# Per-feature-tile start of the first product after each pre-norm, with the PSUM banks of the norm broadcasts chosen by a function

A Trainium2 kernel in raw Bass, reviewed for correctness before it was run.

## The reference

~~~python
import math
import jax
import jax.numpy as jnp
from jax import lax
import numpy as np
D_MODEL = 1024
BATCH = 1
SEQ = 1024
DEPTH = 2
DEC_BATCH = 8
DEC_SEQ = 4
PAST_LEN = 2048
PAGE_SIZE = 128
N_EVEN = (DEPTH + 1) // 2
N_ODD = DEPTH // 2
CONV_CH = D_MODEL // 2
CONV_W = 3
DA_HEADS = 4
DA_DIM = D_MODEL // (4 * DA_HEADS)
DA_WIDTH = 2 * DA_HEADS * DA_DIM
IN0 = 3 * CONV_CH + 3 * DA_WIDTH
ML_HEADS = 4
ML_DIM = D_MODEL // ML_HEADS
ML_CHUNK = 64
IN1 = 4 * D_MODEL + 2 * ML_HEADS
D_FF = -(-8 * D_MODEL // (3 * 256)) * 256
Q_BLOCK = 128
EPS = 1e-6
kernel_name = "hybrid_conv_diffattn_mlstm_decode_step"
def rmsnorm(x, g):
    xf = x.astype(jnp.float32)
    y = xf * lax.rsqrt(jnp.mean(xf * xf, axis=-1, keepdims=True) + EPS)
    return (y * g.astype(jnp.float32)).astype(x.dtype)
def swiglu(x, w_gu, w_down):
    gate, up = jnp.split(x @ w_gu, 2, axis=-1)
    return (jax.nn.silu(gate) * up) @ w_down
def lambda_init(layer):
    return 0.8 - 0.6 * math.exp(-0.3 * layer)
def short_conv(u, conv_w, buf):
    s = u.shape[1]
    ext = jnp.concatenate([buf.astype(u.dtype), u], axis=1)
    y = ext[:, 0:s] * conv_w[0]
    for j in range(1, CONV_W):
        y = y + ext[:, j:j + s] * conv_w[j]
    return y, ext[:, s:]
def diff_attend(q, k, v, mask, lam):
    s = jnp.einsum('bqhcd,bkhcd->bhcqk', q, k).astype(jnp.float32) * (DA_DIM ** -0.5)
    s = jnp.where(mask, s, -jnp.inf)
    p = jax.nn.softmax(s, axis=-1)
    w = p[:, :, 0] - lam * p[:, :, 1]
    return jnp.einsum('bhqk,bkhe->bqhe', w.astype(v.dtype), v)
def mixer_conv_diffattn(u, conv_buf, past_k, past_v, w_in, conv_w, lam_vec, subln_g, w_out, lam_init):
    b, s, _ = u.shape
    proj = u @ w_in
    gate_b, gate_c, xin, q, k, v = jnp.split(
        proj, [CONV_CH, 2 * CONV_CH, 3 * CONV_CH, 3 * CONV_CH + DA_WIDTH, 3 * CONV_CH + 2 * DA_WIDTH], axis=-1)
    conv_y, conv_new = short_conv(gate_c * xin, conv_w, conv_buf)
    y_conv = gate_b * conv_y
    lf = lam_vec.astype(jnp.float32)
    lam = jnp.exp(jnp.sum(lf[0] * lf[1])) - jnp.exp(jnp.sum(lf[2] * lf[3])) + lam_init
    q = q.reshape(b, s, DA_HEADS, 2, DA_DIM)
    k_rows = k.reshape(b, s, DA_HEADS, 2 * DA_DIM)
    v_rows = v.reshape(b, s, DA_HEADS, 2 * DA_DIM)
    if past_k is None:
        keys = k_rows.reshape(b, s, DA_HEADS, 2, DA_DIM)
        n_blk = s // Q_BLOCK
        q_blocks = jnp.moveaxis(q.reshape(b, n_blk, Q_BLOCK, DA_HEADS, 2, DA_DIM), 1, 0)
        k_pos = jnp.arange(s)
        def one_block(args):
            q_blk, i = args
            q_pos = i * Q_BLOCK + jnp.arange(Q_BLOCK)
            return diff_attend(q_blk, keys, v_rows, k_pos[None, :] <= q_pos[:, None], lam)
        attn = lax.map(one_block, (q_blocks, jnp.arange(n_blk)))
        attn = jnp.moveaxis(attn, 0, 1).reshape(b, s, DA_HEADS, 2 * DA_DIM)
    else:
        p = past_k.shape[1]
        keys = jnp.concatenate([past_k.astype(k_rows.dtype), k_rows], axis=1).reshape(b, p + s, DA_HEADS, 2, DA_DIM)
        vals = jnp.concatenate([past_v.astype(v_rows.dtype), v_rows], axis=1)
        mask = jnp.arange(p + s)[None, :] <= (p + jnp.arange(s))[:, None]
        attn = diff_attend(q, keys, vals, mask, lam)
    attn = rmsnorm(attn, subln_g) * (1.0 - lam_init)
    mixed = jnp.concatenate([y_conv, attn.reshape(b, s, DA_WIDTH)], axis=-1) @ w_out
    return mixed, k_rows, v_rows, conv_new
def mlstm_chunkwise(q, k, v, log_i, log_f, c0, n0, m0):
    b, s, h, dh = q.shape
    L = ML_CHUNK if s % ML_CHUNK == 0 else s
    nc = s // L
    def chunks(a):
        a = a.reshape((b, nc, L, h) + a.shape[3:])
        return jnp.moveaxis(jnp.moveaxis(a, 1, 0), 3, 2)
    tri = jnp.tril(jnp.ones((L, L), dtype=bool))
    def step(carry, xs):
        c, n, m = carry
        qi, ki, vi, li, lf = xs
        bc = jnp.cumsum(lf, axis=-1)
        mt = bc + jnp.maximum(m[..., None], lax.cummax(li - bc, axis=2))
        log_d = bc[..., :, None] - bc[..., None, :] + li[..., None, :] - mt[..., :, None]
        dmat = jnp.exp(jnp.where(tri, log_d, -jnp.inf))
        inter = jnp.exp(bc + m[..., None] - mt)
        sqk = jnp.einsum('bhtd,bhsd->bhts', qi, ki) * dmat
        num = inter[..., None] * jnp.einsum('bhtd,bhde->bhte', qi, c) + jnp.einsum('bhts,bhse->bhte', sqk, vi)
        den = inter * jnp.einsum('bhtd,bhd->bht', qi, n) + jnp.sum(sqk, axis=-1)
        h_til = num / jnp.maximum(jnp.abs(den), jnp.exp(-mt))[..., None]
        m_end = mt[..., -1]
        w_end = jnp.exp(bc[..., -1:] - bc + li - m_end[..., None])
        decay = jnp.exp(bc[..., -1] + m - m_end)
        wk = w_end[..., None] * ki
        c_new = decay[..., None, None] * c + jnp.einsum('bhsd,bhse->bhde', wk, vi)
        n_new = decay[..., None] * n + jnp.sum(wk, axis=2)
        return (c_new, n_new, m_end), h_til
    (c, n, m), hs = lax.scan(step, (c0, n0, m0), (chunks(q), chunks(k), chunks(v), chunks(log_i), chunks(log_f)))
    hs = jnp.transpose(hs, (1, 0, 3, 2, 4)).reshape(b, s, h, dh)
    return hs, c, n, m
def mixer_mlstm(u, c0, n0, m0, w_in, b_if, mh_g, w_out):
    b, s, _ = u.shape
    proj = u @ w_in
    q, k, v, o, gates = jnp.split(proj, [D_MODEL, 2 * D_MODEL, 3 * D_MODEL, 4 * D_MODEL], axis=-1)
    gates = gates.astype(jnp.float32) + b_if.astype(jnp.float32)
    log_i = gates[..., :ML_HEADS]
    log_f = jax.nn.log_sigmoid(gates[..., ML_HEADS:])
    def heads(a):
        return a.astype(jnp.float32).reshape(b, s, ML_HEADS, ML_DIM)
    h_til, c, n, m = mlstm_chunkwise(heads(q), heads(k) * (ML_DIM ** -0.5), heads(v), log_i, log_f,
                                     c0.astype(jnp.float32), n0.astype(jnp.float32), m0.astype(jnp.float32))
    hcell = jax.nn.sigmoid(heads(o)) * h_til
    hc = hcell - jnp.mean(hcell, axis=-1, keepdims=True)
    hn = hc * lax.rsqrt(jnp.mean(hc * hc, axis=-1, keepdims=True) + EPS)
    hn = hn.reshape(b, s, D_MODEL) * mh_g.astype(jnp.float32)
    return hn.astype(u.dtype) @ w_out, c, n, m
def trunk(x, state_conv, cache_k, cache_v, page_table, state_C, state_n, state_m, norms,
          w_in0, conv_w0, lam0, subln_g0, w_out0, w_in1, b_if1, mh_g1, w_out1, w_gu, w_down):
    h = x
    ks, vs, convs, cs, ns, ms = [], [], [], [], [], []
    for layer in range(DEPTH):
        j = layer // 2
        g = norms[layer]
        u = rmsnorm(h, g[0])
        if layer % 2 == 0:
            if cache_k is None:
                past_k = None
                past_v = None
            else:
                nb = page_table.shape[0]
                past_k = cache_k[j, page_table].reshape(nb, -1, DA_HEADS, 2 * DA_DIM)
                past_v = cache_v[j, page_table].reshape(nb, -1, DA_HEADS, 2 * DA_DIM)
            mix, k_rows, v_rows, conv_new = mixer_conv_diffattn(
                u, state_conv[j], past_k, past_v, w_in0[j], conv_w0[j], lam0[j], subln_g0[j], w_out0[j],
                lambda_init(layer))
            ks.append(k_rows)
            vs.append(v_rows)
            convs.append(conv_new)
        else:
            mix, c, n, m = mixer_mlstm(u, state_C[j], state_n[j], state_m[j], w_in1[j], b_if1[j], mh_g1[j], w_out1[j])
            cs.append(c)
            ns.append(n)
            ms.append(m)
        h = h + rmsnorm(mix, g[1])
        h = h + rmsnorm(swiglu(rmsnorm(h, g[2]), w_gu[layer], w_down[layer]), g[3])
    return h, jnp.stack(ks), jnp.stack(vs), jnp.stack(convs), jnp.stack(cs), jnp.stack(ns), jnp.stack(ms)
def setup_inputs(seed: int = 0) -> dict:
    key = jax.random.key(seed)
    ks = jax.random.split(key, 24)
    n_pages = PAST_LEN // PAGE_SIZE
    n_used = DEC_BATCH * n_pages
    n_phys = n_used + n_used // 4
    def nrm(k, shape, scale):
        return jax.random.normal(k, shape, jnp.float32) * scale
    return {
        'x_prompt': nrm(ks[0], (BATCH, SEQ, D_MODEL), 1.0),
        'x_sample': nrm(ks[1], (DEC_BATCH, DEC_SEQ, D_MODEL), 1.0),
        'cache_k': nrm(ks[2], (N_EVEN, n_phys, PAGE_SIZE, DA_HEADS, 2 * DA_DIM), 1.0),
        'cache_v': nrm(ks[3], (N_EVEN, n_phys, PAGE_SIZE, DA_HEADS, 2 * DA_DIM), 1.0),
        'state_conv': nrm(ks[4], (N_EVEN, DEC_BATCH, CONV_W - 1, CONV_CH), 1.0),
        'state_C': nrm(ks[5], (N_ODD, DEC_BATCH, ML_HEADS, ML_DIM, ML_DIM), ML_DIM ** -0.5),
        'state_n': nrm(ks[6], (N_ODD, DEC_BATCH, ML_HEADS, ML_DIM), 1.0),
        'state_m': nrm(ks[7], (N_ODD, DEC_BATCH, ML_HEADS), 1.0),
        'page_table': jax.random.permutation(ks[8], n_phys)[:n_used].reshape(DEC_BATCH, n_pages).astype(jnp.int32),
        'norms': 1.0 + nrm(ks[9], (DEPTH, 4, D_MODEL), 0.05),
        'w_in0': nrm(ks[10], (N_EVEN, D_MODEL, IN0), D_MODEL ** -0.5),
        'conv_w0': nrm(ks[11], (N_EVEN, CONV_W, CONV_CH), CONV_W ** -0.5),
        'lam0': nrm(ks[12], (N_EVEN, 4, DA_DIM), 0.1),
        'subln_g0': 1.0 + nrm(ks[13], (N_EVEN, 2 * DA_DIM), 0.05),
        'w_out0': nrm(ks[14], (N_EVEN, D_MODEL, D_MODEL), D_MODEL ** -0.5),
        'w_in1': nrm(ks[15], (N_ODD, D_MODEL, IN1), D_MODEL ** -0.5),
        'b_if1': jnp.concatenate([nrm(ks[16], (N_ODD, ML_HEADS), 0.1),
                                  3.0 + nrm(ks[17], (N_ODD, ML_HEADS), 0.1)], axis=-1),
        'mh_g1': 1.0 + nrm(ks[18], (N_ODD, D_MODEL), 0.05),
        'w_out1': nrm(ks[19], (N_ODD, D_MODEL, D_MODEL), D_MODEL ** -0.5),
        'w_gu': nrm(ks[20], (DEPTH, D_MODEL, 2 * D_FF), D_MODEL ** -0.5),
        'w_down': nrm(ks[21], (DEPTH, D_FF, D_MODEL), D_FF ** -0.5),
    }
def reference(x_prompt, x_sample, cache_k, cache_v, state_conv, state_C, state_n, state_m, page_table,
              norms, w_in0, conv_w0, lam0, subln_g0, w_out0, w_in1, b_if1, mh_g1, w_out1, w_gu, w_down):
    bp = x_prompt.shape[0]
    conv0 = jnp.zeros((N_EVEN, bp, CONV_W - 1, CONV_CH), x_prompt.dtype)
    c0 = jnp.zeros((N_ODD, bp, ML_HEADS, ML_DIM, ML_DIM), jnp.float32)
    n0 = jnp.zeros((N_ODD, bp, ML_HEADS, ML_DIM), jnp.float32)
    m0 = jnp.zeros((N_ODD, bp, ML_HEADS), jnp.float32)
    y_prompt, k_p, v_p, conv_p, c_p, n_p, m_p = trunk(
        x_prompt, conv0, None, None, None, c0, n0, m0, norms,
        w_in0, conv_w0, lam0, subln_g0, w_out0, w_in1, b_if1, mh_g1, w_out1, w_gu, w_down)
    y_sample, k_s, v_s, conv_s, c_s, n_s, m_s = trunk(
        x_sample, state_conv, cache_k, cache_v, page_table, state_C, state_n, state_m, norms,
        w_in0, conv_w0, lam0, subln_g0, w_out0, w_in1, b_if1, mh_g1, w_out1, w_gu, w_down)
    return (y_prompt, y_sample, k_p, v_p, conv_p, c_p, n_p, m_p, k_s, v_s, conv_s, c_s, n_s, m_s)
_drawn_inputs = setup_inputs
def setup_inputs(seed=0):
    import zlib
    import numpy as np
    out = dict(_drawn_inputs(seed))
    spreads = {}
    factors = {}
    for name, (base, spread) in spreads.items():
        noise = np.random.default_rng([zlib.crc32(name.encode()), seed]).standard_normal(out[name].shape)
        drawn = base * np.exp(spread * noise) if base else spread * noise
        out[name] = jnp.asarray(drawn.astype(out[name].dtype))
    for name, factor in factors.items():
        out[name] = (out[name] * factor).astype(out[name].dtype)
    return out
~~~

## The kernel before

This version passed the check below.

Parts that the change does not touch are left out, as marked.

~~~python
import math
from contextlib import ExitStack
import concourse.bass as bass
from concourse import mybir
F32 = mybir.dt.float32
F16 = mybir.dt.float16
I32 = mybir.dt.int32
ALU = mybir.AluOpType
ACT = mybir.ActivationFunctionType
AX = mybir.AxisListType
ds = bass.ds
P = 128
D = 1024
KD = D // P
SEQ = 1024
NB, NS = 8, 4
TS = NB * NS
T = SEQ + TS
GW = T // 3
NTT = SEQ // P + 1
CH = D // 2
HEADS = 4
HC = CH // P
PAGE = 128
NPG = 16
DFF = 2816
KF = 11
WS = 64.0
EPS = 1e-6
LAM_INIT = 0.8 - 0.6 * math.exp(0.0)
BIG = 1e30
MLD = 256
SCALE_DA = 64 ** -0.5
RING = 8
# ... lines 35 to 51 left out
def build(nc, x_p, x_s, cache_k, cache_v, state_conv, state_C, state_n, state_m, page_table, norms, w_in0,
# ... lines 53 to 55 left out
    with ctx:
        def sb(name, shape, dt=F32):
            return ctx.enter_context(nc.sbuf_tensor(name, shape, dt))
        def sem(name):
            return ctx.enter_context(nc.semaphore(name))
# ... lines 61 to 76 left out
        ps = ctx.enter_context(nc.psum_tensor("ps", [P, 8, 512], F32))
        GN = lambda layer, which: (layer * 4 + which) * KD
        GM, GS, GC = 64, 72, 73
        def rows(a, n):
            return arena[:, a:a + n, :]
        def half(region, tiles):
            return region.rearrange("p a t -> p (a t)").bitcast(F16).rearrange(
                "p (l k t) -> p l k t", l=2, k=tiles)
        def group(bank):
            return ps[:, bank:bank + 3, 0:GW]
        def flat(bank, n):
            return ps[:, bank:bank + -(-n // 512), :].rearrange("p b w -> p (b w)")[:, 0:n]
        def alone(eng):
# ... lines 90 to 121 left out
        u_hi = sem("u_hi")
        u_ready = sem("u_ready")
        hid_hi = sem("hid_hi")
        hid_ready = sem("hid_ready")
# ... lines 126 to 129 left out
        outs = [0]
        def over_pairs(eng, n, body, chain=None, per=0):
            if n > 2:
                with eng.Fori(0, n // 2 - 1) as i:
                    if chain:
                        chain.enter(i, per)
                    body(i, 0, False)
                    body(i, 1, False)
                if chain:
                    chain.leave(n // 2 - 1)
            body(n // 2 - 1, 0, False)
            body(n // 2 - 1, 1, True)
        def load_tile(sp, c, r, src, kt, n=P, wait=True):
            s = c % 2
            if wait:
                sp.wait_ge(w_ready, c - 1 + 2 * r)
            alone(sp)
            sp.dma_start(w_raw[:, s, 0:kt * n].rearrange("p (k n) -> p k n", k=kt), src).then_inc(w_loaded[s], 16)
        def split_hi(act, c, r, kt, n=P, first=False):
            s = c % 2
            act.wait_ge(w_loaded[s], 16 * (c // 2 + 1) + 16 * r)
            if not first:
                act.wait_ge(mm_done, c - 1 + 2 * r)
            act.activation(w_split[:, s, 0, 0:kt * n], w_raw[:, s, 0:kt * n], ACT.Copy, scale=WS).then_inc(w_hi, 1)
        def split_lo(dve, c, r, kt, n=P):
            s = c % 2
            dve.wait_ge(w_hi, c + 1 + 2 * r)
            dve.scalar_tensor_tensor(w_split[:, s, 1, 0:kt * n], w_raw[:, s, 0:kt * n], WS,
                                     w_split[:, s, 0, 0:kt * n], ALU.mult, ALU.subtract).then_inc(w_ready, 1)
        def products(pe, c, r, x, kt, m=P, n=P, col=0, bank=None, signal=True):
            s = c % 2
            pe.wait_ge(w_ready, c + 1 + 2 * r)
            pe.wait_ge(evac[s], c // 2 + r)
            b = 3 * s if bank is None else bank
            for k in range(kt):
                for q, (wp, xp) in enumerate(((0, 0), (0, 1), (1, 0))):
                    for g in range(3):
                        ins = pe.matmul(ps[0:m, b + g, 0:GW], w_split[:, s, wp, k * n + col:k * n + col + m],
                                        x[:, xp, k, g * GW:(g + 1) * GW],
                                        start=(k == 0 and q == 0), stop=(k == kt - 1 and q == 2))
            if signal:
                ins.then_inc(mm_done, 1)
        QK, V, CXB, WO0 = 0, 8, 12, 24
        FF0 = 32
        GATES, QKVO, WO1 = FF0 + 60, FF0 + 61, FF0 + 93
        FF1 = WO1 + 8
        END = FF1 + 60
        def at(c, r):
            return c + 1 + 2 * r
        def out_of_banks(c, r):
            return c // 2 + 1 + r
        def w_cols(w, col):
            return w.rearrange("(k p) n -> p k n", p=P)[:, :, col]
        def one(ap):
            return ap.rearrange("p (a t) -> p a t", a=1)
        def add_squares(pool, n):
            for k in range(KD):
                pool.wait_ge(sq_ready, KD * n + k + 1)
                if k == 0:
                    if n:
                        pool.wait_ge(root_sum, norm_q(n - 1) + 1)
                    pool.tensor_copy(ssq, sq[k % 2]).then_inc(ssq_added, 1)
                else:
                    pool.wait_ge(ssq_added, KD * n + k)
                    pool.tensor_tensor(ssq, ssq, sq[k % 2], ALU.add).then_inc(ssq_added, 1)
        def square(act, n, k, r, src):
            if not (n == 0 and k < 2 and isinstance(r, int) and r == 0):
                act.wait_ge(ssq_added, KD * n + k - 1 + 2 * r)
            act.activation(sq[k % 2], src, ACT.Square).then_inc(sq_ready, 1)
        def tiles_of(width):
            return [(t, min(P, width - t * P)) for t in range(-(-width // P))]
        def pe_roots(pe, q, d, srcs, diag, width, bank):
            for t, w in tiles_of(width):
                for k, src in enumerate(srcs):
# ... lines 204 to 206 left out
            for t, w in tiles_of(width):
                pe.wait_ge(root_diag, d + t + 1)
                ins = pe.matmul(flat(bank, width)[:, t * P:t * P + w], ones[0:w, :], diag[0:w, t * P:t * P + w],
                                start=True, stop=True)
            ins.then_inc(root_done, 1)
        def act_roots(act, q, n):
# ... lines 213 to 219 left out
        def dve_roots(dve, chain, q, d, diag, width, eps):
# ... lines 221 to 223 left out
            x, y, z = (roots[:, i, 0:len(ts)] for i in range(3))
            ins = dve.tensor_scalar(roots[:, 0, 0:full], ps[:, 6, 0:full], eps, None, ALU.add)
            if full < len(ts):
                w = ts[-1][1]
                ins = dve.tensor_scalar(roots[0:w, 0, full:full + 1], ps[0:w, 6, full:full + 1], eps, None, ALU.add)
            ins.then_inc(root_in, 1)
            dve.wait_ge(root_in, q + 1)
            dve.wait_ge(root_out, q + 1)
            newton(dve, chain, x, y, z)
            for t, w in ts:
                dve.tensor_scalar(diag[0:w, t * P:t * P + w], ident[0:w, 0:w], z[0:w, t:t + 1], None,
                                  ALU.mult).then_inc(root_diag, 1)
            dve.wait_ge(root_done, q + 1)
        def norm_q(n):
            return HEADS + 1 + n if n else 0
        HEAD_Q, HEAD_D, SAMPLE_Q, SAMPLE_D = 1, NTT, 1 + HEADS, NTT + 8 * HEADS
        def norm_d(n):
            return SAMPLE_D + 1 + NTT * (n - 1) if n else 0
        def pe_norm(pe, n, bank):
            pe.wait_ge(ssq_added, KD * (n + 1))
            pe_roots(pe, norm_q(n), norm_d(n), [ssq], diag_row, T, bank)
        def dve_after(dve, chain, n, layer, which, m):
            dve_roots(dve, chain, norm_q(n), norm_d(n), diag_row, T, D * EPS)
            rs = flat(0, T)
            col = GN(layer, which)
            for k in range(KD):
                chain.link(dve.tensor_tensor(tmp[k % 2], ybuf[:, k, :], rs, ALU.mult))
                dve.scalar_tensor_tensor(hT[:, k, :], tmp[k % 2], gains[:, col + k:col + k + 1], hT[:, k, :],
                                         ALU.mult, ALU.add).then_inc(h_ready, 1)
        def act_before(act, n, h0, m):
            for k in range(KD):
                if n:
                    act.wait_ge(h_ready, h0 + k + 1)
                square(act, n, k, 0, hT[:, k, :])
            act_roots(act, norm_q(n), NTT)
            for k in range(KD):
                act.wait_ge(t_ready, KD * m + k + 1)
                act.activation(u[:, 0, k, :], tmp[k % 2], ACT.Copy).then_inc(u_hi, 1)
        def dve_before(dve, chain, n, layer, which, m):
            dve_roots(dve, chain, norm_q(n), norm_d(n), diag_row, T, D * EPS)
            rs = flat(3, T)
            col = GN(layer, which)
            def lo(k):
                dve.wait_ge(u_hi, KD * m + k + 1)
                dve.tensor_tensor(u[:, 1, k, :], tmp[k % 2], u[:, 0, k, :], ALU.subtract).then_inc(u_ready, 1)
            for k in range(KD):
                if k >= 2:
                    dve.wait_ge(u_ready, KD * m + k - 1)
                dve.scalar_tensor_tensor(tmp[k % 2], hT[:, k, :], gains[:, col + k:col + k + 1], rs,
                                         ALU.mult, ALU.mult).then_inc(t_ready, 1)
                if k:
                    lo(k - 1)
            lo(KD - 1)
        def act_project(act, c0, stage, kt_next):
            def tile(i, j, last):
                split_hi(act, c0 + j + 1, i, kt_next if last else KD)
                act.wait_ge(mm_done, at(c0 + j, i))
                alone(act)
                yt = ybuf[:, ds(2 * i + j, 1), :] if not isinstance(i, int) else ybuf[:, 2 * i + j:2 * i + j + 1, :]
                yt = yt.rearrange("p a (g t) -> p (a g) t", g=3)
                act.activation(yt, group(3 * ((c0 + j) % 2)), ACT.Copy,
                               scale=1 / WS).then_inc(evac[(c0 + j) % 2], 1)
                act.wait_ge(evac[(c0 + j) % 2], out_of_banks(c0 + j, i))
                act.wait_ge(ssq_added, KD * stage + j - 1 + 2 * i)
                alone(act)
                act.activation(by3(sq[j]), yt, ACT.Square).then_inc(sq_ready, 1)
            over_pairs(act, 8, tile)
        def dve_splits(dve, c0, n, kt_next):
            over_pairs(dve, n, lambda i, j, last: split_lo(dve, c0 + j + 1, i, kt_next if last else KD))
        def load_ffn(sp, c0, layer):
            for half_ in range(2):
                c = c0 + 30 * half_
                r0 = half_ * KF * P
                over_pairs(sp, 22, lambda i, j, last: load_tile(
                    sp, c + j, i, w_cols(w_gu[layer], ds(r0 + j * DFF + i * P, P)), KD))
                over_pairs(sp, 8, lambda i, j, last: load_tile(
                    sp, c + 22 + j, i, w_cols(w_down[layer, r0:r0 + KF * P, :], ds((2 * i + j) * P, P)), KF))
        def pe_ffn(pe, c0, layer, m):
            pe.wait_ge(u_ready, KD * (m + 1))
            for half_ in range(2):
                c = c0 + 30 * half_
                over_pairs(pe, 22, lambda i, j, last: products(pe, c + j, i, u, KD))
                pe.wait_ge(hid_ready, 22 * layer + 11 * (half_ + 1))
                over_pairs(pe, 8, lambda i, j, last: products(pe, c + 22 + j, i, hid, KF))
        def act_ffn(act, c0, layer, stage, more):
            for half_ in range(2):
                c, n0 = c0 + 30 * half_, 22 * layer + 11 * half_
                a, b = c % 2, (c + 1) % 2
                def gate_up(i, j, last):
                    split_hi(act, c + j + 1, i, KF if last else KD)
                    if j == 0:
                        act.wait_ge(mm_done, at(c, i))
                        act.wait_ge(evac[b], (c + 1) // 2 + i)
                        act.activation(by3(gate), group(3 * a), ACT.Silu, scale=1 / WS).then_inc(evac[a], 1)
                    else:
                        act.wait_ge(evac[b], out_of_banks(c + 1, i))
                        alone(act)
                        act.activation(hid[:, 0, ds(i, 1), :], one(hidf), ACT.Copy).then_inc(hid_hi, 1)
                over_pairs(act, 22, gate_up)
                def down(i, j, last):
                    e = c + 22 + j
                    if not last or more or half_ == 0:
                        split_hi(act, e + 1, i, KD if last else KF, n=8 if last and half_ else P)
                    yt = ybuf[:, ds(2 * i + j, 1), :].rearrange("p a (g t) -> p (a g) t", g=3)
                    if half_ == 0:
                        act.wait_ge(mm_done, at(e, i))
                        alone(act)
                        act.activation(yt, group(3 * (e % 2)), ACT.Copy, scale=1 / WS).then_inc(evac[e % 2], 1)
                    else:
# ... lines 333 to 335 left out
                        act.activation(by3(sq[j]), yt, ACT.Square).then_inc(sq_ready, 1)
                over_pairs(act, 8, down)
        def dve_ffn(dve, c0, layer, more):
            for half_ in range(2):
                c, n0 = c0 + 30 * half_, 22 * layer + 11 * half_
                a, b = c % 2, (c + 1) % 2
                def gate_up(i, j, last):
                    split_lo(dve, c + j + 1, i, KF if last else KD)
                    if j == 0:
                        return
                    dve.wait_ge(mm_done, at(c + 1, i))
                    dve.wait_ge(evac[a], out_of_banks(c, i))
# ... lines 348 to 353 left out
                    dve.tensor_tensor(hid[:, 1, ds(i, 1), :], one(hidf), hid[:, 0, ds(i, 1), :],
                                      ALU.subtract).then_inc(hid_ready, 1)
                over_pairs(dve, 22, gate_up)
                def down(i, j, last):
                    e = c + 22 + j
                    if not last or more or half_ == 0:
                        split_lo(dve, e + 1, i, KD if last else KF, n=8 if last and half_ else P)
                    if half_ == 0:
# ... lines 362 to 438 left out
        def act_proj0(act, chain):
            def qk(i, j, last):
                split_hi(act, QK + j + 1, i, KD)
                if j == 0:
                    act.wait_ge(mm_done, at(QK, i))
                    alone(act)
                    act.activation(qT[:, ds(i, 1), :].rearrange("p a (g t) -> p (a g) t", g=3), group(0), ACT.Copy,
                                   scale=1 / WS).then_inc(evac[0], 1)
            over_pairs(act, 8, qk)
            def v(i, j, last):
                split_hi(act, V + j + 1, i, KD)
                if j == 0:
# ... lines 451 to 468 left out
        def dve_proj0(dve, chain):
            def qk(i, j, last):
                split_lo(dve, QK + j + 1, i, KD)
                if j:
                    dve.wait_ge(mm_done, at(QK + 1, i))
                    dve.tensor_scalar(kT[:, ds(i, 1), :].rearrange("p a (g t) -> p (a g) t", g=3), group(3), 1 / WS,
                                      None, ALU.mult).then_inc(evac[1], 1)
            over_pairs(dve, 8, qk)
            def v(i, j, last):
                split_lo(dve, V + j + 1, i, KD)
                if j:
                    dve.wait_ge(mm_done, at(V + 1, i))
                    dve.tensor_scalar(vT[:, ds(2 * i + 1, 1), :].rearrange("p a (g t) -> p (a g) t", g=3), group(3),
                                      1 / WS, None, ALU.mult).then_inc(evac[1], 1)
            over_pairs(dve, 4, v)
            per = 2 * 7
# ... lines 485 to 630 left out
        def dve_heads(dve, chain):
            per = 16 * 2 + 8 * 3 + 4
            with dve.Fori(0, HEADS) as h:
# ... lines 634 to 659 left out
                dve_roots(dve, chain, HEAD_Q + h, HEAD_D + 8 * h, diag_h, SEQ, P * EPS)
                dve.tensor_tensor(normed_h, att, flat(4, SEQ), ALU.mult).then_inc(at_ready, 1)
                dve.wait_ge(mix_hi, h + 1)
                dve.scalar_tensor_tensor(mix[:, 1, ds(HC + h, 1), 0:SEQ], one(normed_h), gains[:, GS:GS + 1],
# ... lines 664 to 682 left out
        PT_A, PT_B = 8, NPG + 1 - 8
        def pe_samples(pe):
# ... lines 685 to 688 left out
            with pe.Fori(0, NB // 2) as i:
# ... lines 690 to 707 left out
                def key_scores(f):
# ... lines 709 to 719 left out
                    ins.then_inc(kp_used, 1)
                def weights_t(b, half_):
                    pe.wait_ge(exps, 10 * i + 5 * (b + 1))
                    bank7(2 + 2 * b + half_)
# ... lines 724 to 738 left out
                def values(b, between):
                    pe.wait_ge(misc7_ev, 8 * i + 5 + 2 * b)
                    pe.wait_ge(o_ev, 2 * i + b)
                    for p in range(NPG):
                        f = (2 + b) * NPG + p
                        page_ready(f)
                        pe.matmul(ps[0:TS, 6, :], probs_t[b][:, p * TS:(p + 1) * TS], ring[:, f % RING, :],
                                  start=(p == 0), stop=False).then_inc(page_used, 1)
                        if p in between:
                            between[p]()
                    pe.matmul(ps[0:TS, 6, :], probs_t[b][0:TS, NPG * TS:(NPG + 1) * TS],
                              kv_s_nat[:, 1, :, :].rearrange("p h e -> p (h e)"), start=False,
                              stop=True).then_inc(o_done, 1)
                for b in range(2):
                    own(b)
# ... lines 754 to 793 left out
        def dve_samples(dve, chain):
# ... lines 795 to 802 left out
            with dve.Fori(0, NB // 2) as i:
# ... lines 804 to 806 left out
                def bank_max(b, j):
                    dve.wait_ge(kp_used, 2 * NPG * i + NPG * b + 4 * j + 4)
                    ins = dve.tensor_reduce(sm_max[b][:, j:j + 1], ps[0:TS, 2 + j, :], AX.X, ALU.max)
                    if j == 3:
                        chain.link(ins)
                        chain.link(dve.tensor_reduce(sm_max[b][:, 0:1], sm_max[b], AX.X, ALU.max))
                        dve.tensor_scalar(sm_neg[b], sm_max[b][:, 0:1], -SCALE_DA, None, ALU.mult).then_inc(
                            max_ready, 1)
                def weights_t(b, half_):
                    bank7_done(2 + 2 * b + half_)
                    if half_ == 0:
# ... lines 818 to 823 left out
                def out(b):
# ... lines 825 to 830 left out
                    else:
                        dve.wait_ge(misc7_t, 8 * i)
                    dve.tensor_scalar(o_nat, ps[0:TS, 6, :], sm_rl[b], None, ALU.mult).then_inc(o_ev, 1)
                def out_t(b):
                    bank7_done(6 + b)
# ... lines 836 to 875 left out
            t = arena[:, 27, 0:P]
            dve.tensor_tensor(t, arena[:, 24, 0:P], flat(4, P), ALU.mult).then_inc(at_ready, 1)
            dve.wait_ge(mix_hi, HEADS + 1)
            dve.scalar_tensor_tensor(mix[:, 1, HC:KD, SEQ:T], t.rearrange("p (h t) -> p h t", h=HEADS),
# ... lines 880 to 898 left out
        CSL = 4
# ... lines 900 to 904 left out
        n_nat = hT[0:1 + NB, 7, 640:896]
        r = lambda k: arena[0:HEADS, k, :]
        li, fx, fa, fe, fl, bc, aa, we, mt = (r(16 + k) for k in range(9))
        acol = sb("acol", [P, 3, NTT, HEADS])
# ... lines 909 to 921 left out
        spill = nc.dram_tensor("h_spill", (P, KD, T), F32, kind="Internal").ap()
# ... lines 923 to 931 left out
                                                                             "sd_ready", "qi_ready"))
        up_done, state_ready, num_done = sem("up_done"), sem("state_ready"), sem("num_done")
        cs_loaded, nc_ready, wkb_ready = [sem(f"cs_loaded{i}") for i in range(CSL)], sem("nc_ready"), sem("wkb_ready")
        inter_done = sem("inter_done")
        ups_done, cs_ready, cs_stored = sem("ups_done"), sem("cs_ready"), [sem("cs_stored0"), sem("cs_stored1")]
        state_stored, n_made, n_t = sem("state_stored"), sem("n_made"), sem("n_t")
        n_ev, n_stored = sem("n_ev"), sem("n_stored")
        hc_ready = sem("hc_ready")
        stat_ready = sem("stat_ready")
        mr_in, mr_out = sem("mr_in"), sem("mr_out")
        hs_ready = sem("hs_ready")
        hs_t = sem("hs_t")
        hn_hi, hn_half, hn_done = sem("hn_hi"), sem("hn_half"), sem("hn_done")
        def chunks(row):
            return row[:, 0:SEQ].rearrange("p (c t) -> p c t", t=P)
        def samples(row):
            return row[:, SEQ:T].rearrange("p (b t) -> p b t", b=NB)
        def pe_gates(pe):
            pe.wait_ge(u_ready, KD * 3)
            pe.wait_ge(evac[1], GATES // 2)
            products(pe, GATES, 0, u, KD, m=HEADS, n=8, col=0, bank=0, signal=False)
            products(pe, GATES, 0, u, KD, m=HEADS, n=8, col=HEADS, bank=3)
            pe.wait_ge(evac[0], GATES // 2 + 1)
            pe.wait_ge(rows_ready, 1)
            for k, src in enumerate((aa, we, e_row)):
                for c in range(NTT):
                    w = P if c < NTT - 1 else TS
                    ins = pe.transpose(ps[0:w, 6, (k * NTT + c) * HEADS:(k * NTT + c + 1) * HEADS],
                                       src[:, c * P:c * P + w], ident[0:HEADS, 0:HEADS])
            ins.then_inc(col_t, 1)
        def act_gates(act, chain):
            split_hi(act, QKVO, 0, KD)
            act.wait_ge(mm_done, GATES + 1)
            act.wait_ge(bif_loaded, 16)
            act.activation(by3(li), ps[0:HEADS, 0:3, 0:GW], ACT.Identity, scale=1 / WS, bias=b_if[:, 0:1])
            act.activation(by3(fx), ps[0:HEADS, 3:6, 0:GW], ACT.Identity, scale=1 / WS,
                           bias=b_if[:, 1:2]).then_inc(evac[0], 1)
            act.wait_ge(r_dve, 1)
            chain.link(act.activation(fe, fa, ACT.Exp, scale=-1.0))
# ... lines 971 to 976 left out
        def dve_gates(dve, chain):
# ... lines 978 to 984 left out
            chain.mark(dve.memset(hT[:, 6, 0:2 * 288], 0.0))
            dve.wait_ge(evac[0], GATES // 2 + 1)
            dve.scalar_tensor_tensor(fa, fx, -1.0, fx, ALU.mult, ALU.max).then_inc(r_dve, 1)
            chain.link(dve.tensor_scalar(mt, fx, 0.0, None, ALU.min))
            dve.wait_ge(r_act, 1)
            chain.link(dve.tensor_tensor(fl, mt, fl, ALU.subtract))
# ... lines 991 to 1090 left out
        def pe_mlstm(pe):
            with pe.Fori(0, HEADS) as h:
# ... lines 1093 to 1099 left out
                for src, bank in ((m_row, 0), (i_row, 3)):
# ... lines 1101 to 1103 left out
                    ins.then_inc(bc_t, 1)
                pe.matmul(ps[:, 6, 0:16], sel_h[:, :], decay[:, :], start=True, stop=True).then_inc(bc_t, 1)
                def tokens(t, src, bank, done):
                    for tt in range(2 * t, min(2 * t + 2, NTT)):
                        w = P if tt < NTT - 1 else TS
# ... lines 1109 to 1140 left out
                def numerators(c):
# ... lines 1142 to 1150 left out
                    for k in range(2 if c else 0):
                        pe.matmul(o, q1[:, k, c * P:(c + 1) * P], state[c % 2][:, k, :], start=(k == 0), stop=False)
                    pe.matmul(o, sd[:, c * P:(c + 1) * P], vn[:, c, :], start=(c == 0), stop=True).then_inc(
                        num_done, 1)
                update(0)
# ... lines 1156 to 1189 left out
        def dve_mlstm(dve, chain):
            per = 3 * NTT + 2 * 4 + NB + 1
            with dve.Fori(0, HEADS) as h:
# ... lines 1193 to 1235 left out
                dve.tensor_tensor(sd[0:TS, SEQ:SEQ + TS], ps[0:TS, 2, 0:TS], dec[0:TS, SEQ:SEQ + TS],
                                  ALU.mult).then_inc(sd_ready, 1)
                def outputs(c, bank):
                    w = P if c < NTT - 1 else TS
                    den, d_, r_ = ps[0:w, bank, MLD:MLD + 1], den_[0:w, :], rec_[c % 2][0:w, :]
# ... lines 1241 to 1245 left out
                def normed(c0, c1, w, n):
                    dve.wait_ge(stat_ready, NTT * h + c1)
                    x, y, z = (roots[0:w, i, c0:c1] for i in range(3))
                    dve.tensor_scalar(x, sqs[0:w, c0:c1], MLD * EPS, None, ALU.add).then_inc(mr_in, 1)
                    dve.wait_ge(mr_in, 2 * h + n + 1)
                    dve.wait_ge(mr_out, 2 * h + n + 1)
# ... lines 1252 to 1275 left out
                for b in range(NB):
# ... lines 1277 to 1280 left out
                    dve.wait_ge(kn_ev, 5 * h + 5)
                    dve.tensor_scalar(wk_b[b % 2], wk[0:TS, 8, :], bmask[:, b:b + 1], None, ALU.mult).then_inc(
                        wkb_ready, 1)
                    dve.wait_ge(ups_done, NB * h + b + 1)
# ... lines 1285 to 1309 left out
        def _(sp):
# ... lines 1311 to 1327 left out
            sp.dma_start(b_if[:, :], b_if1.rearrange("a (g h) -> h (a g)", g=2),
                         allow_slow_non_contiguous=True).then_inc(bif_loaded, 16)
            sp.dma_start(m_prev[:, 8:16], state_m.rearrange("a b h -> h (a b)"),
                         allow_slow_non_contiguous=True).then_inc(m0_loaded, 16)
            q_k = lambda i, j: w_cols(w_in0[0], ds(3 * CH + j * CH + i * P, P))
            load_tile(sp, QK, 0, q_k(0, 0), KD, wait=False)
            load_tile(sp, QK + 1, 0, q_k(0, 1), KD, wait=False)
            with sp.Fori(1, HEADS) as i:
                for j in range(2):
# ... lines 1337 to 1366 left out
        def _(pool):
# ... lines 1368 to 1419 left out
            pool.dma_start(m_p.rearrange("a b h -> h (a b)"), m_out[:, 0:1],
                           allow_slow_non_contiguous=True).then_inc(m_stored, 16)
            pool.dma_start(m_s.rearrange("a b h -> h (a b)"), m_out[:, 1:1 + NB],
                           allow_slow_non_contiguous=True).then_inc(m_stored, 16)
            pool.wait_ge(rows_ready, 1)
            with pool.Fori(0, HEADS) as h:
# ... lines 1426 to 1460 left out
        def _(act):
# ... lines 1462 to 1477 left out
            act_project(act, WO0, 1, KD)
            act_roots(act, norm_q(1), NTT)
            act_before(act, 2, 0, 1)
            act_ffn(act, FF0, 0, 3, True)
            act_roots(act, norm_q(3), NTT)
            act_before(act, 4, KD, 2)
            act_gates(act, chain)
            act_mlstm(act, chain)
            act_project(act, WO1, 5, KD)
            act_roots(act, norm_q(5), NTT)
            act_before(act, 6, 2 * KD, 3)
            act_ffn(act, FF1, 1, 7, False)
            act_roots(act, norm_q(7), NTT)
            for tt in range(0, NTT, 2):
                w = P if tt < NTT - 1 else TS
                act.wait_ge(y_t, tt + 1)
                act.activation(arena[0:w, tt, 0:D], flat(2 * (tt % 3), 1024)[0:w, :], ACT.Copy).then_inc(y_ev[0], 1)
        @block.vector
        def _(dve):
# ... lines 1497 to 1504 left out
            t = ps[:, 7, :]
            dve.tensor_scalar(gains[:, 0:64], t[:, 0:64], math.sqrt(D), None, ALU.mult)
            dve.tensor_scalar(gains[:, GM:GM + 8], t[:, 64:72], math.sqrt(MLD), None, ALU.mult)
            dve.tensor_scalar(gains[:, GS:GS + 1], t[:, 72:73], math.sqrt(P) * (1 - LAM_INIT), None, ALU.mult)
            dve.tensor_copy(gains[:, GC:GC + 12], t[:, 73:85])
            dve.tensor_copy(nT[:, :, :, :].rearrange("p b h k -> p (b h k)"), t[:, 128:192])
            chain.link(dve.tensor_copy(stT[:, :, :].rearrange("p k n -> p (k n)"), t[:, 256:320]))
            dve.wait_ge(misc_ev, 1)
            chain.link(dve.scalar_tensor_tensor(neg_lam, lam_e[:, 1:2], -LAM_INIT, lam_e[:, 0:1], ALU.add,
                                                ALU.subtract))
            split_lo(dve, QK, 0, KD)
            for tt in range(1, NTT, 2):
                dve.wait_ge(x_t, tt + 1)
                dve.tensor_copy(hT[:, :, tt * P:(tt + 1) * P],
                                flat(2 * (tt % 3), 1024).rearrange("p (k t) -> p k t", t=P)).then_inc(x_ev[1], 1)
            dve_before(dve, chain, 0, 0, 0, 0)
            dve.wait_ge(const_ready, 1)
            dve_proj0(dve, chain)
            dve.wait_ge(conv_t, 1)
            dve.tensor_copy(conv_nat[:, :], ps[0:2 + 2 * NB, 7, :]).then_inc(conv_ev, 1)
            dve_heads(dve, chain)
            dve_samples(dve, chain)
            dve_splits(dve, WO0, 8, KD)
            dve_after(dve, chain, 1, 0, 1, 0)
            dve_before(dve, chain, 2, 0, 2, 1)
            dve_ffn(dve, FF0, 0, True)
            dve_after(dve, chain, 3, 0, 3, 1)
            dve_before(dve, chain, 4, 1, 0, 2)
            dve_gates(dve, chain)
            dve_mlstm(dve, chain)
            dve_splits(dve, WO1, 8, KD)
            dve.wait_ge(restored, 16)
            dve_after(dve, chain, 5, 1, 1, 2)
            dve_before(dve, chain, 6, 1, 2, 3)
            dve_ffn(dve, FF1, 1, False)
            dve_after(dve, chain, 7, 1, 3, 3)
            for tt in range(1, NTT, 2):
                dve.wait_ge(y_t, tt + 1)
                dve.tensor_copy(arena[:, tt, 0:D], flat(2 * (tt % 3), 1024)).then_inc(y_ev[1], 1)
        @block.tensor
        def _(pe):
            pe.wait_ge(const_ready, 1)
            pe.wait_ge(gain_loaded, 96)
            pe.transpose(ps[:, 7, 0:85], gains_nat, ident[0:85, 0:85])
            pe.transpose(ps[:, 7, 128:192], n_rows, ident[0:64, 0:64])
            for k in range(HC):
                ins = pe.transpose(ps[:, 7, 256 + 2 * NB * k:256 + 2 * NB * (k + 1)], sc_nat[:, k * P:(k + 1) * P],
                                   ident[0:2 * NB, 0:2 * NB])
            ins.then_inc(misc_t, 1)
            for tt in range(NTT):
                w = P if tt < NTT - 1 else TS
                pe.wait_ge(x_loaded[tt], 16)
                if tt >= 3:
                    pe.wait_ge(x_ev[(tt - 3) % 2], (tt - 3) // 2 + 1)
                for k in range(KD):
                    ins = pe.transpose(flat(2 * (tt % 3), 1024)[:, k * P:k * P + w],
                                       arena[0:w, tt, k * P:(k + 1) * P], ident[0:w, 0:w])
                ins.then_inc(x_t, 1)
            pe_norm(pe, 0, 3)
            pe.wait_ge(u_ready, KD)
            over_pairs(pe, 8, lambda i, j, last: products(pe, QK + j, i, u, KD))
            over_pairs(pe, 4, lambda i, j, last: products(pe, V + j, i, u, KD))
            with pe.Fori(0, 2) as i:
                for m in range(6):
                    products(pe, CXB + m, 3 * i, u, KD)
            pe.wait_ge(evac[0], WO0 // 2)
            pe.wait_ge(evac[1], WO0 // 2)
            pe.wait_ge(mix_ready, HEADS)
            for k in range(HC):
                ins = pe.transpose(ps[0:2 + 2 * NB, 7, k * P:(k + 1) * P], conv_new[:, k, :], ident[:, :])
            ins.then_inc(conv_t, 1)
            pe.wait_ge(conv_ev, 1)
            pe_heads(pe)
            pe_samples(pe)
            pe.wait_ge(mix_ready, HEADS + 1)
            over_pairs(pe, 8, lambda i, j, last: products(pe, WO0 + j, i, mix, KD))
            pe_norm(pe, 1, 0)
            pe_norm(pe, 2, 3)
            pe_ffn(pe, FF0, 0, 1)
            pe_norm(pe, 3, 0)
            pe_norm(pe, 4, 3)
            pe_gates(pe)
            pe_mlstm(pe)
            pe.wait_ge(hn_done, HEADS)
            over_pairs(pe, 8, lambda i, j, last: products(pe, WO1 + j, i, hn, KD))
            pe_norm(pe, 5, 0)
            pe_norm(pe, 6, 3)
            pe_ffn(pe, FF1, 1, 3)
            pe_norm(pe, 7, 0)
            pe.wait_ge(h_ready, 4 * KD)
            for tt in range(NTT):
                w = P if tt < NTT - 1 else TS
                if tt >= 3:
                    pe.wait_ge(y_ev[(tt - 3) % 2], (tt - 3) // 2 + 1)
                for k in range(KD):
                    ins = pe.transpose(flat(2 * (tt % 3), 1024)[0:w, k * P:(k + 1) * P], hT[:, k, tt * P:tt * P + w],
                                       ident[:, :])
                ins.then_inc(y_t, 1)
INS = ["x_prompt", "x_sample", "cache_k", "cache_v", "state_conv", "state_C", "state_n", "state_m", "page_table",
       "norms", "w_in0", "conv_w0", "lam0", "subln_g0", "w_out0", "w_in1", "b_if1", "mh_g1", "w_out1", "w_gu", "w_down"]
OUTS = [(1, SEQ, D), (NB, NS, D), (1, 1, SEQ, HEADS, P), (1, 1, SEQ, HEADS, P), (1, 1, 2, CH),
        (1, 1, HEADS, MLD, MLD), (1, 1, HEADS, MLD), (1, 1, HEADS), (1, NB, NS, HEADS, P), (1, NB, NS, HEADS, P),
        (1, NB, 2, CH), (1, NB, HEADS, MLD, MLD), (1, NB, HEADS, MLD), (1, NB, HEADS)]
def kernel(**inputs):
    import numpy as np
    import concourse.bacc as bacc
    from concourse.bass_utils import run_bass_kernel_spmd
    nc = bacc.Bacc("TRN2", target_bir_lowering=False, num_devices=1,
                   dynamic_dma_scratch_size=4096)
    arrays, args = {}, []
    for name in INS:
        a = np.ascontiguousarray(inputs[name])
        arrays[f"in_{name}"] = a
        args.append(nc.dram_tensor(f"in_{name}", a.shape, mybir.dt.from_np(a.dtype), kind="ExternalInput").ap())
    for i, shape in enumerate(OUTS):
        args.append(nc.dram_tensor(f"out_{i}", shape, F32, kind="ExternalOutput").ap())
    build(nc, *args)
    r = run_bass_kernel_spmd(nc, [arrays], core_ids=[0])
    return tuple(r.results[0][f"out_{i}"] for i in range(len(OUTS)))
~~~

## The change

The first weight tile after each pre-norm should no longer sit idle until all eight feature tiles of `u` are normalised and split. `products` takes a `made` argument and waits on `u_ready` one k tile at a time, so matmuls run while the vector and scalar engines finish the later tiles. Because the vector engine is still reading the broadcast root from PSUM in that window, `root_bank(n)` places it in the three banks the first product does not use. The bank arguments of `pe_norm`, the bank constants in `dve_after` and `dve_before`, and the unused `m` of `dve_after` are dropped.

~~~diff
--- before.py
+++ after.py
@@ -155,14 +155,16 @@
             s = c % 2
             dve.wait_ge(w_hi, c + 1 + 2 * r)
             dve.scalar_tensor_tensor(w_split[:, s, 1, 0:kt * n], w_raw[:, s, 0:kt * n], WS,
                                      w_split[:, s, 0, 0:kt * n], ALU.mult, ALU.subtract).then_inc(w_ready, 1)
-        def products(pe, c, r, x, kt, m=P, n=P, col=0, bank=None, signal=True):
+        def products(pe, c, r, x, kt, m=P, n=P, col=0, bank=None, signal=True, made=None):
             s = c % 2
             pe.wait_ge(w_ready, c + 1 + 2 * r)
             pe.wait_ge(evac[s], c // 2 + r)
             b = 3 * s if bank is None else bank
             for k in range(kt):
+                if made is not None:
+                    pe.wait_ge(u_ready, KD * made + k + 1)
                 for q, (wp, xp) in enumerate(((0, 0), (0, 1), (1, 0))):
                     for g in range(3):
                         ins = pe.matmul(ps[0:m, b + g, 0:GW], w_split[:, s, wp, k * n + col:k * n + col + m],
                                         x[:, xp, k, g * GW:(g + 1) * GW],
@@ -238,14 +240,16 @@
             return HEADS + 1 + n if n else 0
         HEAD_Q, HEAD_D, SAMPLE_Q, SAMPLE_D = 1, NTT, 1 + HEADS, NTT + 8 * HEADS
         def norm_d(n):
             return SAMPLE_D + 1 + NTT * (n - 1) if n else 0
-        def pe_norm(pe, n, bank):
+        def pe_norm(pe, n):
             pe.wait_ge(ssq_added, KD * (n + 1))
-            pe_roots(pe, norm_q(n), norm_d(n), [ssq], diag_row, T, bank)
-        def dve_after(dve, chain, n, layer, which, m):
+            pe_roots(pe, norm_q(n), norm_d(n), [ssq], diag_row, T, root_bank(n))
+        def root_bank(n):
+            return (0, 3)[n % 2 == 0] if n < 5 else (0, 3)[n % 2]
+        def dve_after(dve, chain, n, layer, which):
             dve_roots(dve, chain, norm_q(n), norm_d(n), diag_row, T, D * EPS)
-            rs = flat(0, T)
+            rs = flat(root_bank(n), T)
             col = GN(layer, which)
             for k in range(KD):
                 chain.link(dve.tensor_tensor(tmp[k % 2], ybuf[:, k, :], rs, ALU.mult))
                 dve.scalar_tensor_tensor(hT[:, k, :], tmp[k % 2], gains[:, col + k:col + k + 1], hT[:, k, :],
@@ -260,9 +264,9 @@
                 act.wait_ge(t_ready, KD * m + k + 1)
                 act.activation(u[:, 0, k, :], tmp[k % 2], ACT.Copy).then_inc(u_hi, 1)
         def dve_before(dve, chain, n, layer, which, m):
             dve_roots(dve, chain, norm_q(n), norm_d(n), diag_row, T, D * EPS)
-            rs = flat(3, T)
+            rs = flat(root_bank(n), T)
             col = GN(layer, which)
             def lo(k):
                 dve.wait_ge(u_hi, KD * m + k + 1)
                 dve.tensor_tensor(u[:, 1, k, :], tmp[k % 2], u[:, 0, k, :], ALU.subtract).then_inc(u_ready, 1)
@@ -298,12 +302,12 @@
                     sp, c + j, i, w_cols(w_gu[layer], ds(r0 + j * DFF + i * P, P)), KD))
                 over_pairs(sp, 8, lambda i, j, last: load_tile(
                     sp, c + 22 + j, i, w_cols(w_down[layer, r0:r0 + KF * P, :], ds((2 * i + j) * P, P)), KF))
         def pe_ffn(pe, c0, layer, m):
-            pe.wait_ge(u_ready, KD * (m + 1))
             for half_ in range(2):
                 c = c0 + 30 * half_
-                over_pairs(pe, 22, lambda i, j, last: products(pe, c + j, i, u, KD))
+                over_pairs(pe, 22, lambda i, j, last: products(pe, c + j, i, u, KD,
+                                                               made=m if half_ == 0 and not last else None))
                 pe.wait_ge(hid_ready, 22 * layer + 11 * (half_ + 1))
                 over_pairs(pe, 8, lambda i, j, last: products(pe, c + 22 + j, i, hid, KF))
         def act_ffn(act, c0, layer, stage, more):
             for half_ in range(2):
@@ -946,11 +950,10 @@
             return row[:, 0:SEQ].rearrange("p (c t) -> p c t", t=P)
         def samples(row):
             return row[:, SEQ:T].rearrange("p (b t) -> p b t", b=NB)
         def pe_gates(pe):
-            pe.wait_ge(u_ready, KD * 3)
+            products(pe, GATES, 0, u, KD, m=HEADS, n=8, col=0, bank=0, signal=False, made=2)
             pe.wait_ge(evac[1], GATES // 2)
-            products(pe, GATES, 0, u, KD, m=HEADS, n=8, col=0, bank=0, signal=False)
             products(pe, GATES, 0, u, KD, m=HEADS, n=8, col=HEADS, bank=3)
             pe.wait_ge(evac[0], GATES // 2 + 1)
             pe.wait_ge(rows_ready, 1)
             for k, src in enumerate((aa, we, e_row)):
@@ -1524,21 +1527,21 @@
             dve.tensor_copy(conv_nat[:, :], ps[0:2 + 2 * NB, 7, :]).then_inc(conv_ev, 1)
             dve_heads(dve, chain)
             dve_samples(dve, chain)
             dve_splits(dve, WO0, 8, KD)
-            dve_after(dve, chain, 1, 0, 1, 0)
+            dve_after(dve, chain, 1, 0, 1)
             dve_before(dve, chain, 2, 0, 2, 1)
             dve_ffn(dve, FF0, 0, True)
-            dve_after(dve, chain, 3, 0, 3, 1)
+            dve_after(dve, chain, 3, 0, 3)
             dve_before(dve, chain, 4, 1, 0, 2)
             dve_gates(dve, chain)
             dve_mlstm(dve, chain)
             dve_splits(dve, WO1, 8, KD)
             dve.wait_ge(restored, 16)
-            dve_after(dve, chain, 5, 1, 1, 2)
+            dve_after(dve, chain, 5, 1, 1)
             dve_before(dve, chain, 6, 1, 2, 3)
             dve_ffn(dve, FF1, 1, False)
-            dve_after(dve, chain, 7, 1, 3, 3)
+            dve_after(dve, chain, 7, 1, 3)
             for tt in range(1, NTT, 2):
                 dve.wait_ge(y_t, tt + 1)
                 dve.tensor_copy(arena[:, tt, 0:D], flat(2 * (tt % 3), 1024)).then_inc(y_ev[1], 1)
         @block.tensor
@@ -1559,11 +1562,10 @@
                 for k in range(KD):
                     ins = pe.transpose(flat(2 * (tt % 3), 1024)[:, k * P:k * P + w],
                                        arena[0:w, tt, k * P:(k + 1) * P], ident[0:w, 0:w])
                 ins.then_inc(x_t, 1)
-            pe_norm(pe, 0, 3)
-            pe.wait_ge(u_ready, KD)
-            over_pairs(pe, 8, lambda i, j, last: products(pe, QK + j, i, u, KD))
+            pe_norm(pe, 0)
+            over_pairs(pe, 8, lambda i, j, last: products(pe, QK + j, i, u, KD, made=None if last else 0))
             over_pairs(pe, 4, lambda i, j, last: products(pe, V + j, i, u, KD))
             with pe.Fori(0, 2) as i:
                 for m in range(6):
                     products(pe, CXB + m, 3 * i, u, KD)
@@ -1577,21 +1579,21 @@
             pe_heads(pe)
             pe_samples(pe)
             pe.wait_ge(mix_ready, HEADS + 1)
             over_pairs(pe, 8, lambda i, j, last: products(pe, WO0 + j, i, mix, KD))
-            pe_norm(pe, 1, 0)
-            pe_norm(pe, 2, 3)
+            pe_norm(pe, 1)
+            pe_norm(pe, 2)
             pe_ffn(pe, FF0, 0, 1)
-            pe_norm(pe, 3, 0)
-            pe_norm(pe, 4, 3)
+            pe_norm(pe, 3)
+            pe_norm(pe, 4)
             pe_gates(pe)
             pe_mlstm(pe)
             pe.wait_ge(hn_done, HEADS)
             over_pairs(pe, 8, lambda i, j, last: products(pe, WO1 + j, i, hn, KD))
-            pe_norm(pe, 5, 0)
-            pe_norm(pe, 6, 3)
+            pe_norm(pe, 5)
+            pe_norm(pe, 6)
             pe_ffn(pe, FF1, 1, 3)
-            pe_norm(pe, 7, 0)
+            pe_norm(pe, 7)
             pe.wait_ge(h_ready, 4 * KD)
             for tt in range(NTT):
                 w = P if tt < NTT - 1 else TS
                 if tt >= 3:
~~~

## The check

The check is the build for the chip, then a run in the instruction-level simulator with its race detector on. The run must end, and the outputs must be finite and agree with the reference within bounds. The ways it can end:

A. it passes
B. a data race: two accesses to the same memory (SBUF, PSUM or DRAM) that nothing orders, a PSUM bank conflict among them
C. a semaphore race: a wait that different increments can meet, or an increment or clear that is not ordered with a wait and can change what the wait sees
D. deadlock or hang: instructions wait on each other for ever, whether the build finds the cycle, the simulator stops, or the run times out
E. NaN or inf turns up in an output or on the way
F. wrong values: finite, but they differ from the reference by more than the check allows
G. a read of memory that was never written or still holds another tile's data, or an access out of bounds
H. the build refuses the kernel: no space, an operand or instruction that the hardware rules do not allow, or a check of the builder such as low-precision accumulation
I. the chip stops the program with an error

## The review, before the run

**Root broadcast against early products (greatest risk).** The tensor engine now writes PSUM while `dve_before` still reads `rs = flat(root_bank(n), T)`. T is 1056, so the broadcast covers three banks. The two must never share a bank.
- `root_bank` gives 3, 0, 3, 0, 3 for n = 0..4 and 3, 0, 3 for n = 5..7.
- n=0: root in banks 3–5. QK is 0, so s=0 and the product goes to banks 0–2.
- n=2: root in 3–5. FF0 is 32, even, so banks 0–2.
- n=4: root in 3–5. The first gates product has `bank=0`.
- n=6: WO1 = 32+93 = 125 and FF1 = 133, odd, so the product takes banks 3–5. The root is now in 0–2. The old bank 3 would have collided here, and the function covers it.

**The next tile enters the root's banks.** The first tile waits on `KD * made + k + 1` up to k=7, so it cannot finish before all eight `u_ready` increments. The last increment follows `lo(7)`, which waits `u_hi`. That follows `t_ready`, the completion of the last read of `rs`. Tile 1, 33 or 134, and the second gates product in bank 3, are therefore ordered after every read. For the second gates product this holds although it passes no `made`.

**Earlier contents of the banks that are now written sooner.**
- n=0: x transposes occupied banks 0–5. `pe_norm` waits `ssq_added`, which needs the squares of the complete `hT`, so the copies are out.
- n=2 and n=4: the post-norm root in banks 0–2 is read by a `chain.link`ed `tensor_tensor`, then `h_ready`, the squares and `ssq_added` lead to the tensor engine.
- FF1: the n=5 root in banks 3–5 is closed by the same path.
- n=5 and n=7 now write banks 3–5. Tiles 131 and 191 lived there. For WO1, `act_project` waits `evac` before squaring, so `ssq_added >= 48` implies evacuation. The matching FFN lines are partly left out, but the old bank-0 choice needed the same of tile 192.
- n=6 writes banks 0–2, last held by tile 132, also evacuated.
- The final transposes use banks 0–5 after `pe.wait_ge(h_ready, 4 * KD)`, which follows all n=7 reads.

**Operand readiness.** `u[:, 0, k]` is written by the scalar engine and `u[:, 1, k]` by `lo(k)`, which waits `u_hi` for k. `u_ready` k+1 therefore covers both halves that the three products read. Later k tiles are at disjoint addresses.

**Counts.** `u_ready` is raised only by `lo` in the code shown, eight times per m. The m values 0, 1, 2, 3 of `dve_before` match `made` 0 (QK), 1 (FF0), 2 (gates), 3 (FF1). Inside `Fori` the threshold is constant and the semaphore only grows, so later trips pass at once. The `last` tile and the second FFN half omit the wait, and their data is already complete. Per-k waits on increments from one engine already exist for `t_ready` and `h_ready`.

**Deadlock.** While the tensor engine waits mid-tile, `dve_before` and `act_before` need nothing from it. The first weight tile is split before the norm: tile 0 by the explicit `split_lo`, 32 and 133 by `dve_splits`, 92 by the last `down`. `evac[0] >= 46` for the gates is met by even tiles 0..90. `evac[1] >= 66` for FF1 is met by odd tiles 1..131. The moved `evac[1]` wait still precedes the bank-3 product.

**Accumulation.** A wait inside an open group puts no other matmul into those banks. `start` and `stop` and the summing order are unchanged, so the values should match the previous version.

**Signatures.** All eight `pe_norm` calls and all four `dve_after` calls are updated. Other `products` callers take the default `made=None`. `made=0` is tested with `is not None`, so it is honoured.

**Least trust.** The parity choice in `root_bank`, in particular n=6 against FF1. The arithmetic closes it; what remains is code not shown.

Chances: A 93%, B 3%, C 1%, D 1%, E 0.3%, F 0.7%, G 0.3%, H 0.5%, I 0.2%.

Forecast: A

## The result

The version passed the check.

## An earlier try

An earlier version of this change deadlocked:

~~~text
DeadlockException: Deadlock detected!
simulate(): machine quiescent with 43 timeline(s) still parked — deadlock:
  core 0 I-1599: parked on SemWait { wait: SyncWait { sync_type: semaphore, id: 103, ant_name: Some("w_ready"), wait_mode: sem_ge_reg, wait_value: None, wait_reg: Some("SP_tmp_1596") }, receive_overhead_ns: 0 }
  core 0 I-2168: parked on SemWait { wait: SyncWait { sync_type: semaphore, id: 126, ant_name: Some("sq_ready"), wait_mode: sem_ge_imm, wait_value: Some(17), wait_reg: None }, receive_overhead_ns: 8 }
  core 0 I-3052: parked on SemWait { wait: SyncWait { sync_type: semaphore, id: 129, ant_name: Some("root_in"), wait_mode: sem_ge_imm, wait_value: Some(7), wait_reg: None }, receive_overhead_ns: 8 }
  core 0 I-3054: parked on DeviceAcquire { device: Engine { engine: Activation, component: WAIT_STAGE }, role: OTHER, parts: DeviceParts { mask: 65535, mode: 0 } }
  core 0 I-5175: parked on SemWait { wait: SyncWait { sync_type: semaphore, id: 128, ant_name: Some("root_sum"), wait_mode: sem_ge_imm, wait_value: Some(7), wait_reg: None }, receive_overhead_ns: 7 }
[cut]
~~~

From that version to this one:

~~~diff
--- before.py
+++ after.py
@@ -237,20 +237,18 @@
                                   ALU.mult).then_inc(root_diag, 1)
             dve.wait_ge(root_done, q + 1)
         def norm_q(n):
             return HEADS + 1 + n if n else 0
         HEAD_Q, HEAD_D, SAMPLE_Q, SAMPLE_D = 1, NTT, 1 + HEADS, NTT + 8 * HEADS
         def norm_d(n):
             return SAMPLE_D + 1 + NTT * (n - 1) if n else 0
         def pe_norm(pe, n):
             pe.wait_ge(ssq_added, KD * (n + 1))
-            if n:
-                pe.wait_ge(h_ready, KD * ((n + 1) // 2))
             pe_roots(pe, norm_q(n), norm_d(n), [ssq], diag_row, T, root_bank(n))
         def root_bank(n):
             return (0, 3)[n % 2 == 0] if n < 5 else (0, 3)[n % 2]
         def dve_after(dve, chain, n, layer, which):
             dve_roots(dve, chain, norm_q(n), norm_d(n), diag_row, T, D * EPS)
             rs = flat(root_bank(n), T)
             col = GN(layer, which)
             for k in range(KD):
                 chain.link(dve.tensor_tensor(tmp[k % 2], ybuf[:, k, :], rs, ALU.mult))
~~~

## Which parts matter

Each of these was run through the same check:

- the change without its part at lines 264 to 305 (from `rs = flat(3, T)`) of the kernel before: gave wrong values ("output 0 (1, 1024, 1024): relative error 7.210e-02 (under 2e-2 is asked for); farthest at (0, 379, 42): -3.450087308883667 for -2.6211369037628174 / output 1 (8, 4, 1024): relative error 7.236e-02 (under 2e-2 is asked for); farthest at (3, 1, 130): -2.7502105236053467 for -2.0666604042053223 / output 2 (1, 1, 1024, 4, 128): relative error 6.019e-07 (under 2e-2 is asked for); farthest at (0, 0, 107, 1, 37): 2.119633197784424 for 2.119640350341797")

## Why

**The broadcast and the early products use different banks.** `pe_norm` writes the root to `root_bank(n)`, and `dve_before` reads it through `rs = flat(root_bank(n), T)`. With T = 1056 that is three banks.

- For n = 0, 2 and 4 the function gives 3, so the root is in banks 3 to 5. Tiles 0 and 32 are even and take `b = 3 * s` = 0. The first gates product has `bank=0`. Both sides are disjoint.
- For n = 6, GATES = 92, QKVO = 93, WO1 = 125 and FF1 = 133. Tile 133 is odd, so its product takes banks 3 to 5, and the root is in 0 to 2.

The slip nearest at hand is to keep bank 3 for n = 6. The tensor engine would then start tile 133 in banks the vector engine is still reading, because `pe.wait_ge(u_ready, KD * made + k + 1)` opens at the first feature tile. Not run.

**Writer and reader must agree on the bank.** The run with a part left out shows this. It restored `rs = flat(3, T)` in `dve_before` and the full `u_ready` wait in `pe_ffn`, and kept `root_bank` in `pe_norm`.

For n = 0, 2 and 4 both sides still say 3. For n = 6 the tensor engine writes bank 0 and the vector engine reads bank 3, where by `root_bank(5)` = 3 the previous norm's root lies. The report names neither a race nor a NaN.

The report is wrong values: outputs 0 and 1 have relative errors of 7.210e-02 and 7.236e-02. Output 2, layer 0's keys, still agrees. That fits a fault confined to the last pre-norm. That the stale contents were exactly the n = 5 root is inferred.

**The next product enters the root's banks only after the last read.** The first tile cannot end before its wait for k = 7. The eighth increment comes from `lo(KD - 1)`, issued after every read of `rs`, and it waits `u_hi`, hence `t_ready`. Tiles 1, 33 and 134 and the second gates product follow in the tensor engine's order. Dropping the wait for later k would break this for the second gates product. Not run.

**Both halves of `u` are ready.** `lo(k)` waits for the high half, writes the low half and raises `u_ready`. One count covers the three products of that k. The counts 0 to 3 of `made` match the m of the four `dve_before` calls.

**No extra wait is needed before the root.** The earlier try had `pe.wait_ge(h_ready, KD * ((n + 1) // 2))` in `pe_norm`.

In code order, the tensor engine's `pe_norm` for n = 1 waits for `h_ready` at 8 before `pe_roots`. The vector engine's `dve_after` for n = 1 runs `dve_roots` before the loop that first raises `h_ready`. So the tensor engine waits for increments behind a root that only its own later `pe_roots` can feed.

The dump fits: `norm_q(1)` is 6, so `root_sum` and `root_in` at 7 are waits of this norm. `sq_ready` at 17 is the first square of n = 2, in `add_squares`. The tensor engine's own line is not among those printed. The two versions differ only by this wait, and the one without it passes.

The wait is also redundant for even n. `act_before` waits `act.wait_ge(h_ready, h0 + k + 1)` before each square, and `pe_norm` waits for all the squares through `ssq_added`.

**Not settled.** The left-out run reverted two hunks together, so it does not test the finer waits in `pe_ffn` by themselves. The other parts have no such run. No timing is shown, so the gain is unmeasured. Ordering in the lines left out rests on the pass itself.

## On a chip

The Trainium skill's page "PSUM — Partial Sum Buffer" reports that a matmul write and a vector read of different banks run clean, while the same bank and quadrant accessed at once gives error 1004 and mostly wrong reads, so the new overlap rests on the bank choice in the code. No chip run of this kernel is shown, and neither is whether the earlier start saves time.

## The review in hindsight

The forecast was right. The deciding step was counting the tile numbers through to "WO1 = 32+93 = 125 and FF1 = 133, odd" and setting that parity against `root_bank(6)`. It found that the old bank 3 would have met the product, and that the function moves the root to banks 0 to 2. The second support was tracing the eighth `u_ready` increment back to the last read of `rs`, which closes the entry of the next tile into the root's banks.

The deadlock paragraph also asked the right question: whether the engines that raise `u_ready` need anything from the tensor engine while it waits. The earlier try failed on that kind of cycle, one engine waiting for a count that lay behind its own unissued work.

One gap is real though small. The review never states that `pe_norm` and `dve_before` must call the same function with the same n; it works from the bank numbers as if writer and reader were one. The run with `flat(3, T)` and the full `u_ready` wait in `pe_ffn` restored shows that a mismatch there can give wrong values with no race reported. The call lists in the kernel and the diff would have closed it in one line, since the n passed to each `pe_norm` matches the n of the corresponding `dve_before` or `dve_after`.

## What to carry to other kernels

When a consumer is allowed to start before its producer's whole loop is done, list the banks that loop still reads and set them against the consumer's banks at every call site, with the parity worked out in numbers. Where a bank number becomes a function, check that writer and reader both use it with the same argument: a mismatch can be ordered and finite, and then shows up only as wrong values. Before adding a safety wait, ask whether the increments it needs lie behind work that the waiting engine has still to issue.
